# FFN input phase rescheduled: first two column groups split at the middle of the contraction, with partial sums kept in SBUF, and the modulation and affine work redistributed

A Trainium2 kernel in Tile, reviewed for correctness before it was run.

## The reference

~~~python
import math
import jax, jax.numpy as jnp
from jax import lax
import numpy as np
D_MODEL = 2048
BATCH = 1
SEQ = 256
DEPTH = 1
D_MIX = D_MODEL
D_MLSTM = D_MIX // 2
D_HGRN = D_MIX - D_MLSTM
M_HEADS = 4
M_DV = D_MLSTM // M_HEADS
M_DQK = M_DV // 2
H_HEADS = 8
H_DH = D_HGRN // H_HEADS
CONV_W = 4
CHUNK = 64
D_FF = int(math.ceil(8 * D_MODEL / 3 / 256)) * 256
N_MOD = 6
EPS = 1e-5
DEEPNORM_ALPHA = (2 * DEPTH) ** 0.25
DEEPNORM_BETA = (8 * DEPTH) ** -0.25
IN_COLS = (2 * M_HEADS * M_DQK,
           D_MLSTM,
           D_MLSTM,
           M_HEADS,
           M_HEADS,
           D_HGRN,
           D_HGRN,
           D_HGRN,
           D_HGRN)
D_IN = sum(IN_COLS)
SPLIT_IDX = tuple(int(s) for s in np.cumsum(IN_COLS)[:-1])
kernel_name = "hymba_mlstm_hgrn2_deepnorm_adaln"
def layer_norm(x, g, b):
    xf = x.astype(jnp.float32)
    mu = xf.mean(-1, keepdims=True)
    var = jnp.square(xf - mu).mean(-1, keepdims=True)
    return ((xf - mu) * lax.rsqrt(var + EPS)).astype(x.dtype) * g + b
def head_norm(h, w, center):
    hf = h.astype(jnp.float32)
    if center:
        hf = hf - hf.mean(-1, keepdims=True)
    hf = hf * lax.rsqrt(jnp.square(hf).mean(-1, keepdims=True) + EPS)
    return hf.reshape(h.shape[0], h.shape[1], -1) * w
def causal_dwconv(x, w, b):
    T = x.shape[1]
    xp = jnp.pad(x, ((0, 0), (CONV_W - 1, 0), (0, 0)))
    return sum(w[j] * xp[:, j:j + T] for j in range(CONV_W)) + b
def to_chunks(a):
    B, T = a.shape[:2]
    a = a.reshape((B, T // CHUNK, CHUNK) + a.shape[2:])
    return jnp.moveaxis(a, (1, 3), (0, 2))
def from_chunks(a):
    a = jnp.moveaxis(a, (0, 2), (1, 3))
    return a.reshape((a.shape[0], -1) + a.shape[3:])
def mlstm_chunkwise(q, k, v, ig, fg):
    f32 = jnp.float32
    B, T, H, dk = q.shape
    dv = v.shape[-1]
    q = q.astype(f32) * dk ** -0.5
    k = k.astype(f32)
    v = v.astype(f32)
    log_f = jax.nn.log_sigmoid(fg.astype(f32))
    ig = ig.astype(f32)
    causal = jnp.tril(jnp.ones((CHUNK, CHUNK), dtype=bool))
    def step(carry, xs):
        C_prev, n_prev, m_prev = carry
        qc, kc, vc, ic, lfc = xs
        b = jnp.cumsum(lfc, axis=-1)
        logD = jnp.where(causal, b[..., :, None] - b[..., None, :] + ic[..., None, :], -jnp.inf)
        m_inter = b + m_prev[..., None]
        m_t = jnp.maximum(m_inter, logD.max(-1))
        Dw = jnp.exp(logD - m_t[..., None])
        w_inter = jnp.exp(m_inter - m_t)
        S = jnp.einsum('bhtd,bhsd->bhts', qc, kc) * Dw
        num = jnp.einsum('bhts,bhsv->bhtv', S, vc) + w_inter[..., None] * jnp.einsum('bhtd,bhdv->bhtv', qc, C_prev)
        den = S.sum(-1) + w_inter * jnp.einsum('bhtd,bhd->bht', qc, n_prev)
        h = num / jnp.maximum(jnp.abs(den), jnp.exp(-m_t))[..., None]
        b_last = b[..., -1]
        log_w_end = b_last[..., None] - b + ic
        m_new = jnp.maximum(b_last + m_prev, log_w_end.max(-1))
        w_end = jnp.exp(log_w_end - m_new[..., None])
        decay = jnp.exp(b_last + m_prev - m_new)
        C_new = decay[..., None, None] * C_prev + jnp.einsum('bhs,bhsd,bhsv->bhdv', w_end, kc, vc)
        n_new = decay[..., None] * n_prev + jnp.einsum('bhs,bhsd->bhd', w_end, kc)
        return (C_new, n_new, m_new), h
    init = (jnp.zeros((B, H, dk, dv), f32), jnp.zeros((B, H, dk), f32), jnp.zeros((B, H), f32))
    xs = (to_chunks(q), to_chunks(k), to_chunks(v), to_chunks(ig), to_chunks(log_f))
    _, hs = lax.scan(step, init, xs)
    return from_chunks(hs)
def hgrn2_chunkwise(q, f_pre, i, lb):
    f32 = jnp.float32
    B, T, H, dh = q.shape
    q = jax.nn.silu(q.astype(f32))
    f_pre = f_pre.astype(f32)
    log_f = jnp.logaddexp(jnp.log(lb), jnp.log1p(-lb) + jax.nn.log_sigmoid(f_pre))
    k = (1.0 - lb) * jax.nn.sigmoid(-f_pre)
    v = i.astype(f32)
    causal = jnp.tril(jnp.ones((CHUNK, CHUNK), dtype=bool))[:, :, None]
    def step(S_prev, xs):
        qc, kc, vc, lfc = xs
        b = jnp.cumsum(lfc, axis=2)
        rel = jnp.where(causal, b[:, :, :, None, :] - b[:, :, None, :, :], -jnp.inf)
        A = jnp.einsum('bhtd,bhsd,bhtsd->bhts', qc, kc, jnp.exp(rel))
        o = jnp.einsum('bhts,bhsv->bhtv', A, vc) + jnp.einsum('bhtd,bhdv->bhtv', qc * jnp.exp(b), S_prev)
        b_last = b[:, :, -1:, :]
        S_new = jnp.exp(b_last[:, :, 0, :])[..., None] * S_prev + jnp.einsum('bhsd,bhsv->bhdv', kc * jnp.exp(b_last - b), vc)
        return S_new, o
    init = jnp.zeros((B, H, dh, dh), f32)
    xs = (to_chunks(q), to_chunks(k), to_chunks(v), to_chunks(log_f))
    _, os_ = lax.scan(step, init, xs)
    return from_chunks(os_)
def token_mixer(u, w_in, conv_w, conv_b, b_ig, b_fg, mnorm_w, hnorm_w, lb, w_out):
    B, T, _ = u.shape
    proj = u @ w_in
    qk_m, v_m, o_m, ig, fg, q_h, f_h, i_h, g_h = jnp.split(proj, SPLIT_IDX, axis=-1)
    qk_m = jax.nn.silu(causal_dwconv(qk_m, conv_w, conv_b))
    q_m, k_m = jnp.split(qk_m, 2, axis=-1)
    h_m = mlstm_chunkwise(q_m.reshape(B, T, M_HEADS, M_DQK), k_m.reshape(B, T, M_HEADS, M_DQK),
                          v_m.reshape(B, T, M_HEADS, M_DV), ig + b_ig, fg + b_fg)
    y_m = head_norm(h_m, mnorm_w, True) * jax.nn.sigmoid(o_m.astype(jnp.float32))
    shp = (B, T, H_HEADS, H_DH)
    h_h = hgrn2_chunkwise(q_h.reshape(shp), f_h.reshape(shp), i_h.reshape(shp), lb.reshape(H_HEADS, H_DH))
    y_h = head_norm(h_h, hnorm_w, False) * jax.nn.silu(g_h.astype(jnp.float32))
    y = jnp.concatenate([y_m, y_h], axis=-1).astype(u.dtype)
    return y @ w_out
def swiglu(u, w_gate, w_up, w_down):
    return (jax.nn.silu(u @ w_gate) * (u @ w_up)) @ w_down
def setup_inputs(seed: int = 0) -> dict:
    key = jax.random.key(seed)
    ks = jax.random.split(key, 24)
    n = jax.random.normal
    D = D_MODEL
    return {
        "x": n(ks[0], (BATCH, SEQ, D), jnp.float32),
        "c": n(ks[1], (BATCH, D), jnp.float32),
        "w_mod": n(ks[2], (DEPTH, D, N_MOD * D), jnp.float32) * (0.5 * D ** -0.5),
        "b_mod": 0.01 * n(ks[3], (DEPTH, N_MOD * D), jnp.float32),
        "w_in": n(ks[4], (DEPTH, D, D_IN), jnp.float32) * D ** -0.5,
        "conv_w": n(ks[5], (DEPTH, CONV_W, 2 * M_HEADS * M_DQK), jnp.float32) * CONV_W ** -0.5,
        "conv_b": 0.01 * n(ks[6], (DEPTH, 2 * M_HEADS * M_DQK), jnp.float32),
        "b_igate": 0.1 * n(ks[7], (DEPTH, M_HEADS), jnp.float32),
        "b_fgate": jnp.linspace(3.0, 6.0, M_HEADS, dtype=jnp.float32) + 0.1 * n(ks[8], (DEPTH, M_HEADS), jnp.float32),
        "mlstm_norm_w": 1.0 + 0.02 * n(ks[9], (DEPTH, D_MLSTM), jnp.float32),
        "hgrn_norm_w": 1.0 + 0.02 * n(ks[10], (DEPTH, D_HGRN), jnp.float32),
        "lb_logits": 0.1 * n(ks[11], (DEPTH, D_HGRN), jnp.float32),
        "w_out": n(ks[12], (DEPTH, D_MIX, D), jnp.float32) * (D_MIX ** -0.5 * DEEPNORM_BETA),
        "ln1_g": 1.0 + 0.02 * n(ks[13], (DEPTH, D), jnp.float32),
        "ln1_b": 0.01 * n(ks[14], (DEPTH, D), jnp.float32),
        "w_gate": n(ks[15], (DEPTH, D, D_FF), jnp.float32) * D ** -0.5,
        "w_up": n(ks[16], (DEPTH, D, D_FF), jnp.float32) * D ** -0.5,
        "w_down": n(ks[17], (DEPTH, D_FF, D), jnp.float32) * (D_FF ** -0.5 * DEEPNORM_BETA),
        "ln2_g": 1.0 + 0.02 * n(ks[18], (DEPTH, D), jnp.float32),
        "ln2_b": 0.01 * n(ks[19], (DEPTH, D), jnp.float32),
    }
def reference(x, c, w_mod, b_mod, w_in, conv_w, conv_b, b_igate, b_fgate, mlstm_norm_w, hgrn_norm_w,
              lb_logits, w_out, ln1_g, ln1_b, w_gate, w_up, w_down, ln2_g, ln2_b):
    p = jax.nn.softmax(lb_logits.astype(jnp.float32), axis=0)
    cs = jnp.cumsum(p, axis=0)
    lb_all = cs - cs[0:1]
    c_act = jax.nn.silu(c)
    for l in range(DEPTH):
        mod = c_act @ w_mod[l] + b_mod[l]
        sh1, sc1, g1, sh2, sc2, g2 = jnp.split(mod[:, None, :], N_MOD, axis=-1)
        u = x * (1.0 + sc1) + sh1
        y = token_mixer(u, w_in[l], conv_w[l], conv_b[l], b_igate[l], b_fgate[l],
                        mlstm_norm_w[l], hgrn_norm_w[l], lb_all[l], w_out[l])
        x = layer_norm(DEEPNORM_ALPHA * x + (1.0 + g1) * y, ln1_g[l], ln1_b[l])
        u = x * (1.0 + sc2) + sh2
        y = swiglu(u, w_gate[l], w_up[l], w_down[l])
        x = layer_norm(DEEPNORM_ALPHA * x + (1.0 + g2) * y, ln2_g[l], ln2_b[l])
    return x
_first_inputs = setup_inputs
def setup_inputs(seed=0):
    import zlib
    import numpy as np
    out = dict(_first_inputs(seed))
    spreads = {}
    factors = {'b_mod': 5.032,
     'conv_b': 8.0,
     'b_igate': 64.0,
     'mlstm_norm_w': 37.952,
     'hgrn_norm_w': 30.743,
     'ln1_b': 5.252,
     'ln2_g': 8.16,
     'ln2_b': 16.567}
    for name, (base, spread) in spreads.items():
        noise = np.random.default_rng([zlib.crc32(name.encode()), seed]).standard_normal(out[name].shape)
        drawn = base * np.exp(spread * noise) if base else spread * noise
        out[name] = __import__('jax').numpy.asarray(drawn.astype(out[name].dtype))
    for name, factor in factors.items():
        out[name] = (out[name] * factor).astype(out[name].dtype)
    return out
_narrow_inputs = setup_inputs
def setup_inputs(seed=0):
    out = dict(_narrow_inputs(seed))
    wider = {'mlstm_norm_w': 4.64, 'hgrn_norm_w': 4.18, 'ln2_g': 3.22, 'ln2_b': 3.23}
    for name, times in wider.items():
        mean = out[name].mean()
        out[name] = (mean + times * (out[name] - mean)).astype(out[name].dtype)
    return out
_drawn_inputs = setup_inputs
def setup_inputs(seed=0):
    import zlib
    import numpy as np
    out = dict(_drawn_inputs(seed))
    spreads = {}
    factors = {}
    for name, (base, spread) in spreads.items():
        noise = np.random.default_rng([zlib.crc32(name.encode()), seed]).standard_normal(out[name].shape)
        drawn = base * np.exp(spread * noise) if base else spread * noise
        out[name] = __import__('jax').numpy.asarray(drawn.astype(out[name].dtype))
    for name, factor in factors.items():
        out[name] = (out[name] * factor).astype(out[name].dtype)
    return out
~~~

## The kernel before

This version passed the check below.

Parts that the change does not touch are left out, as marked.

~~~python
import concourse.bass as bass
from concourse import mybir
F32 = mybir.dt.float32
F32R = mybir.dt.float32r
U8 = mybir.dt.uint8
AF = mybir.ActivationFunctionType
ALU = mybir.AluOpType
P = 128
T = 256
D = 2048
KT = D // P
DFF = 5632
FB = DFF // P
ALPHA = 2.0 ** 0.25
EPS = 1e-5
TINY = 2.0**-63
LOGMAX = 43.5
LEVELS = (2, 4, 8, 16, 32)
SECT = {"fq": 3080, "qk": 0, "i": 5128, "g": 6152, "v": 1024, "o": 2048}
ORDER = ("qk", "g", "i", "v")
def stages(*ends):
    out, done = [], {}
    for names, end in ends:
        for n in names.split():
            for i in range(1 if n == "fq" else 2):
                out.append((n, i, done.get((n, i), 0), end))
                done[n, i] = end
    return out
STAGES = stages(("fq qk g i v", 4), ("qk g i v", 8), ("fq qk g i v", 16), ("o", 16))
LAG = 0
FIRST = 34
MIX = (("qk g i", "first"), ("v", "second"), ("o", "p last n"))
NATIVE = ((), ())
PRI = dict(w=400, e=0, m=-200, c=2500)
SKEW = 14
PK = {}
_at = 0
for _n, _w in (("bmod", 96), ("cw", 32), ("cb", 8), ("mn", 8), ("hn", 8), ("lb", 8), ("l1g", 16), ("l1b", 16), ("l2g", 16), ("l2b", 16), ("big", 1), ("bfg", 1), ("c", 16)):
    PK[_n] = (_at, _at + _w)
    _at += _w
NPK = _at
NCST = 320
NMK = 384
PE_SECT = ()
DVE_SECT = ()
RATE = (0.45, 0.4, 0.5)
CFG = dict(big=10, med=10, wr=4, mr=2, wh=5, wl=5, s5=4, t=3, cm=2)
def win_plan():
    plan = []
    def cols(s, i, k0, n):
        c0 = SECT[s] + 512 * i
        for k in range(k0, k0 + n, 4):
            if s in "iv":
                plan.extend([(k, 2, c0, 512), (k + 2, 2, c0, 512)])
            else:
                plan.extend([(k, 4, c0, 256), (k, 4, c0 + 256, 256)])
    for s, i, k0, k1 in STAGES:
        if s == "fq":
            for k in range(k0, k1):
                for c in range(2):
                    plan.append((k, 1, SECT["fq"] + 1024 * c, 1024))
        else:
            cols(s, i, k0, k1 - k0)
    return plan
def build(nc, tc, d):
    from contextlib import ExitStack
    with ExitStack() as ctx:
        cst = ctx.enter_context(tc.tile_pool(name="cst", bufs=1))
        wr = ctx.enter_context(tc.tile_pool(name="wr", bufs=CFG["wr"]))
        wh = ctx.enter_context(tc.tile_pool(name="wh", bufs=CFG["wh"]))
        wl = ctx.enter_context(tc.tile_pool(name="wl", bufs=CFG["wl"]))
        mr = ctx.enter_context(tc.tile_pool(name="mr", bufs=CFG["mr"]))
        big = ctx.enter_context(tc.tile_pool(name="big", bufs=CFG["big"]))
        med = ctx.enter_context(tc.tile_pool(name="med", bufs=CFG["med"]))
        sm = ctx.enter_context(tc.tile_pool(name="sm", bufs=2))
        psp = ctx.enter_context(tc.tile_pool(name="psp", bufs=8, space=bass.MemoryType.PSUM))
        cnt = [0]
        def A(dt=F32, n=2048, name="a"):
            cnt[0] += 1
            return big.tile([P, n], dt, tag="a", name=f"{name}{cnt[0]}")
        def M(n=1024, name="m", dt=F32):
            cnt[0] += 1
            return med.tile([P, n], dt, tag="m", name=f"{name}{cnt[0]}")
        def ps():
            cnt[0] += 1
            return psp.tile([P, 512], F32, tag="ps", name=f"ps{cnt[0]}")
        def S(n, tag, p=P, bufs=None, dt=F32):
            cnt[0] += 1
            kw = {} if bufs is None else {"bufs": bufs}
            return sm.tile([p, n], dt, tag=tag, name=f"{tag}{cnt[0]}", **kw)
        sets = {AF.Exp: "natural_log_exp_and_others", AF.Ln: "natural_log_exp_and_others", AF.Silu: "silu_and_others", AF.Sigmoid: "sigmoid_and_others"}
        table = {"set": None, "load": None, "used": []}
        order = mybir.DependencyInfo(mybir.DependencyClass.NoSync, mybir.DependencyReason.DATA)
        def use_set(f):
            if table["set"] == sets[f]:
                return
            load = nc.scalar.preload_act_table_set(sets[f]).ins
            for i in table["used"]:
                tc.add_manual_dep(load, i.name, order, reason="table")
            table.update(set=sets[f], load=load, used=[])
        def act(out, in_, f, **kw):
            if f in sets:
                use_set(f)
            i = nc.scalar.activation(out, in_, f, **kw).ins
            if f in sets:
                tc.add_manual_dep(i, table["load"].name, order, reason="table")
                table["used"].append(i)
            return i
        tt = nc.vector.tensor_tensor
        ts = nc.vector.tensor_scalar
        stt = nc.vector.scalar_tensor_tensor
        mm = nc.tensor.matmul
        cb = cst.tile([P, D], F32, name="cb")
        nc.sync.dma_start(cb, d["c"].broadcast_to([P, D]))
        pk = cst.tile([P, NPK], F32, name="pk")
        nc.sync.dma_start(pk, d["pk"])
        kc = cst.tile([P, NCST], F32, name="kc")
        kr = cst.tile([P, 256], F32R, name="kr")
        mk = cst.tile([P, NMK], U8, name="mk")
# ... lines 120 to 122 left out
        eps = cst.tile([P, 1], F32, name="eps")
        nc.gpsimd.memset(eps, EPS)
        ones = {}
        for n in (128, 256):
            ones[n] = cst.tile([P, P], F32, name=f"ones{n}")
            nc.gpsimd.memset(ones[n], 1.0 / n)
        one = cst.tile([P, P], F32, name="one1")
        nc.gpsimd.memset(one, 1.0)
        for i in range(2):
            o = cb[:, 1024 * i : 1024 * i + 1024]
            act(o, o, AF.Silu)
        init = cst.tile([P, 96], F32, name="init")
        nc.vector.tensor_copy(init, pc("bmod", 0, 96))
        for s in (1, 2, 4, 5):
            ts(init[:, 16 * s : 16 * s + 16], pc("bmod", 16 * s, 16), 1.0, None, ALU.add)
        ca = cst.tile([P, 16], F32, name="ca")
        act(ca, pc("c", 0, 16), AF.Silu)
        modc = cst.tile([P, 96], F32, name="modc")
        def mod(j):
            t = mr.tile([P, D], F32, tag="m", name=f"m{j}")
            nc.sync.dma_start(t, d["wmod"][j])
            table["mod"] = nc.vector.tensor_tensor_reduce(t, t, cb, 1.0, init[:, j : j + 1], ALU.mult, ALU.add, modc[:, j : j + 1]).ins
            yield
        def run(gen):
            for _ in gen:
                pass
        def mod_pe(i, s):
            acc = psp.tile([P, 512], F32, tag="ps", name=f"mp{s}")
            for k in range(KT):
                t = mr.tile([P, 2048], F32, tag="m", name=f"mk{s}_{k}")
                nc.sync.dma_start(t, d["wmk"][KT * i + k])
                for j in range(4):
                    mm(acc[32 * j : 32 * j + 32, :], ca[:, k : k + 1].broadcast_to([P, 32]), t[:, 512 * j : 512 * j + 512], start=k == 0, stop=k == KT - 1, tile_position=(0, 32 * j), skip_group_check=True)
                if k < KT - 1:
                    yield
            row = S(512, "s5", bufs=CFG["s5"])
            act(row, acc, AF.Copy)
            o = ps()
            for j in range(4):
                nc.tensor.transpose(o[:, P * j : P * j + P], row[:, P * j : P * j + P], ident)
            for j in range(4):
                c = slice(16 * s + j, 16 * s + 16, 4)
                tt(modc[:, c], o[:, P * j : P * j + P : 32], init[:, c], ALU.add)
            yield
        def col(s, k):
            return modc[:, 16 * s + k : 16 * s + k + 1]
        def wtile(src, n=2048, cut=1024):
            for a in range(0, n, cut):
                m = min(cut, n - a)
                cnt[0] += 1
                r = wr.tile([P, 1024], F32, tag="w", name=f"wr{cnt[0]}")
                nc.sync.dma_start(r[:, :m], src[a // cut][:, :m])
                h = wh.tile([P, 1024], F32R, tag="h", name=f"wh{cnt[0]}")
                l = wl.tile([P, 1024], F32R, tag="l", name=f"wl{cnt[0]}")
                with tc.high_priority(PRI["w"]):
                    act(h[:, :m], r[:, :m], AF.Copy)
                    tt(l[:, :m], r[:, :m], h[:, :m].bitcast(F32), ALU.subtract)
                yield h, l
        def wraw(src):
            for a in range(2):
                cnt[0] += 1
                r = wr.tile([P, 1024], F32, tag="w", name=f"wr{cnt[0]}")
                nc.sync.dma_start(r, src[a])
                yield r, None
        def gN(bank, w, nk, n, u, k0, first, last):
            for b in range(n // P):
                o = bank[:, b * T : b * T + T]
                for k in range(nk):
                    mm(o, w[:, k * n + b * P : k * n + b * P + P], kt(u, k0 + k), start=first and k == 0 and b == 0, stop=last and k == nk - 1, skip_group_check=True)
        def split(hi, lo, src):
            act(hi, src, AF.Copy)
            tt(lo, src, hi.bitcast(F32), ALU.subtract)
        def pair(n):
            return [A(F32R, name=f"{n}h{i}") for i in range(2)], [A(F32R, name=f"{n}l{i}") for i in range(2)]
# ... lines 197 to 201 left out
        def gB(banks, h, l, nk, n, uh, ul, k0, first, last):
            for b in range(n // P):
                o = banks[b // 2][:, (b % 2) * T : (b % 2) * T + T]
                for k in range(nk):
                    wsl = slice(k * n + b * P, k * n + b * P + P)
                    st = first and k == 0 and b % 2 == 0
                    en = last and k == nk - 1
                    mm(o, h[:, wsl], kt(uh, k0 + k), start=st, stop=False, skip_group_check=True)
                    mm(o, h[:, wsl], kt(ul, k0 + k), start=False, stop=False, skip_group_check=True)
                    mm(o, l[:, wsl], kt(uh, k0 + k), start=False, stop=en, skip_group_check=True)
        def gA(banks, h, l, nk, n, uh, ul, k0, first, last):
            for t in range(2):
                o = banks[t][:, :n]
                for k in range(nk):
                    w = slice(k * n, k * n + n)
                    a = kt(uh, k0 + k)[:, t * P : t * P + P]
                    b = kt(ul, k0 + k)[:, t * P : t * P + P]
                    mm(o, a, h[:, w], start=first and k == 0, stop=False, skip_group_check=True)
                    mm(o, a, l[:, w], start=False, stop=False, skip_group_check=True)
                    mm(o, b, h[:, w], start=False, stop=last and k == nk - 1, skip_group_check=True)
        uh, ul = pair("u")
        xt = {}
# ... lines 224 to 231 left out
        def evac(g, s, i, b):
            if s == "fq":
                o = acc["q" if i < 4 else "f"][:, (i % 4) * 512 : (i % 4) * 512 + 512]
            elif s in "iv":
                o = acc[s][:, i[1] * 1024 + i[0] * 512 : i[1] * 1024 + i[0] * 512 + 512]
            else:
                o = acc[s][:, i * 512 : i * 512 + 512]
            with tc.high_priority(PRI["e"]):
                if g == 0:
                    act(o, b, AF.Copy)
                else:
                    tt(o, b, o, ALU.add)
        wi = [0]
        def next_win():
# ... lines 246 to 250 left out
        def lower_bound():
            e, pr = lbt[:, 0:8], lbt[:, 8:16]
            tt(e, pc("lb", 0, 8), pc("lb", 0, 8), ALU.subtract)
            act(e, e, AF.Exp)
            nc.vector.reciprocal(pr, e)
            tt(pr, pr, e, ALU.mult)
            tt(lb, pr, pr, ALU.subtract)
            ts(oml, lb, -1.0, 1.0, ALU.mult, ALU.add)
        todo = [k for k in range(KT) for _ in range(3)]
        def prep(n):
            while len(todo) > 3 * (KT - n):
                k = todo.pop(0)
                w = len(todo) % 3
                if w == 2:
                    run(mod(16 + k))
                elif w == 1:
                    run(mod(k))
                else:
                    make_u(k)
        def fq_part(k0, k1):
            banks = [ps() for _ in range(8)]
            for k in range(k0, k1):
                prep(k + 1)
                if k == 3:
# ... lines 275 to 277 left out
                    nc.vector.tensor_copy(mk, mf)
                    act(kr[:, 0:P], ident, AF.Copy)
                    act(kr[:, P:], kc[:, 192:320], AF.Copy)
                for c, (h, l) in enumerate(next_win()):
                    gB(banks[4 * c : 4 * c + 4], h, l, 1, 1024, uh, ul, k, k == k0, k == k1 - 1)
                    yield
            if k1 == KT:
                next(ga)
            for i in range(8):
                evac(k0, "fq", i, banks[i])
        def tile_part(s, i, k0, k1):
            banks = [ps(), ps()]
            prep(k1)
            for k in range(k0, k1, 4):
                for c, (h, l) in enumerate(next_win()):
                    if s in "iv":
                        gA(banks, h, l, 2, 512, uh, ul, k + 2 * c, k == k0 and c == 0, k == k1 - 4 and c == 1)
                    else:
                        gB(banks[c : c + 1], h, l, 4, 256, uh, ul, k, k == k0, k == k1 - 4)
                    yield
            for j in range(2):
                evac(k0, s, (i, j) if s in "iv" else 2 * i + j, banks[j])
        def part(s, i, k0, k1):
            return fq_part(k0, k1) if s == "fq" else tile_part(s, i, k0, k1)
        def work(st):
            return sum((k1 - k0) * (4 if s == "fq" else 1) for s, i, k0, k1 in st)
        gt = {}
        def gates():
            raw = M(576, name="wg")
            nc.sync.dma_start(raw, d["wg"])
            h = wh.tile([P, 1024], F32R, tag="h", name="wgh")[:, :576]
            l = wl.tile([P, 1024], F32R, tag="l", name="wgl")[:, :576]
            with tc.high_priority(PRI["w"]):
                split(h, l, raw)
            o = psp.tile([P, 512], F32, tag="ps", name="gps")
            for k in range(KT):
                w = slice(36 * k, 36 * k + 36)
                mm(o[:36, :T], h[:, w], kt(uh, k), start=k == 0, stop=False, skip_group_check=True)
                mm(o[:36, :T], h[:, w], kt(ul, k), start=False, stop=False, skip_group_check=True)
                mm(o[:36, :T], l[:, w], kt(uh, k), start=False, stop=k == KT - 1, skip_group_check=True)
            yield
            r0, r1 = M(name="grow")[:4], M(name="grow")[:4]
            row = lambda i: (r0 if i < 4 else r1)[:, (i % 4) * T : (i % 4) * T + T]
            act(row(0), o[:4, :T], AF.Identity, bias=pc("big")[:4])
            act(row(1), o[32:36, :T], AF.Identity, bias=pc("bfg")[32:36])
# ... lines 323 to 326 left out
            nc.gpsimd.memset(row(3), 1.0)
            nc.vector.tensor_tensor_scan(row(4), row(3), row(1), 0.0, ALU.mult, ALU.add)
            tt(row(0), row(0), row(4), ALU.subtract)
            nc.vector.tensor_tensor_scan(row(5), row(3), row(0), 0.0, ALU.mult, ALU.max)
# ... lines 331 to 360 left out
        def hgrn(hf):
            W = 1024
# ... lines 363 to 387 left out
            G = q
            tt(G, q, f, ALU.mult)
            AT = A4 = None
            for li, c in enumerate((1, 2, 4, 8, 16, 32, 64)):
# ... lines 392 to 414 left out
                if c == 32:
                    AT = [M(768, name="AT") for _ in range(2)]
# ... lines 417 to 461 left out
        def mlstm_p():
            qk = acc["qk"]
            gt["pr"] = [M(768, name="pr") for _ in range(2)]
            for h in range(4):
# ... lines 466 to 477 left out
                mm(s[:, T : T + P], k[:, P:T], q[:, P:T], start=True, stop=True, skip_group_check=True)
                stt(pr, s[:, :384], P ** -0.5, pr, ALU.mult, ALU.mult)
                yield
        def b2(ap):
# ... lines 482 to 484 left out
        def mlstm_n():
# ... lines 486 to 488 left out
            for i in range(2):
                for n in (2 * i, 2 * i + 1, 4 + 2 * i, 5 + 2 * i):
                    act(v8[:, n], v8[:, n], AF.Copy, accum_out=vs[:, n : n + 1])
                    ts(vs[:, n : n + 1], vs[:, n : n + 1], -1.0 / 256, None, ALU.mult)
                    act(v8[:, n], v8[:, n], AF.Identity, bias=vs[:, n : n + 1])
                yield
            for h in range(4):
# ... lines 496 to 516 left out
                mm(dn[:, :T], ones[256], sq[:, T:], start=False, stop=True, skip_group_check=True)
                tt(r2, dn[:, :T], r2, ALU.mult)
                act(r2, r2, AF.Ln, bias=eps)
                stt(ld, ld, 2.0, r2, ALU.mult, ALU.add)
                act(ld, ld, AF.Exp, scale=-0.5)
                tt(d3(hh), d3(nm), b2(ld), ALU.mult)
                yield
        def hgrn_f():
# ... lines 525 to 527 left out
        def mlstm_f():
            yy["h0"], yy["l0"] = A(F32R, name="yh"), A(F32R, name="yl")
            for b in range(8):
                o = slice(b * T, b * T + T)
                stt(gt["hm"][:, o], gt["hm"][:, o], pc("mn", b), O[:, o], ALU.mult, ALU.mult)
                if b % 2:
                    o = slice(b * T - T, b * T + T)
                    split(yy["h0"][:, o], yy["l0"][:, o], gt["hm"][:, o])
        def step(gen):
            return next(gen, 0) is None
        from itertools import chain
        gt["x"] = 0
        order2 = list(range(32, 48)) + [j + k for k in range(KT) for j in (64, 48)]
        modq = (None for j in order2[:FIRST] for _ in mod(j))
        credit = [0.0]
        def mods_some(a):
            credit[0] += a
            while credit[0] >= 1:
                credit[0] -= 1
                next(modq, 0)
# ... lines 548 to 575 left out
        def second():
            yield from conv()
            act(acc["g"], acc["g"], AF.Silu)
            yield
        def last():
# ... lines 581 to 583 left out
        PLAN = [(a.split(), chain(*[gens[x][0] for x in b.split()]), sum(gens[x][1] for x in b.split())) for a, b in MIX]
        V = acc["v"]
        for names, gen, n in PLAN:
            sts = [st for st in tail if st[0] in names]
            if names == ["o"]:
                acc["o"] = A(name="o") if "o" not in acc else acc["o"]
            steps = sum((st[3] - st[2]) // 2 for st in sts)
            c = 0.0
            for st in sts:
                for _ in part(*st):
                    c += n / steps
                    while c >= 1:
                        c -= 1
                        step(gen)
                    mods_some(RATE[1 if names == ["o"] else 0])
            run(gen)
        O = acc["o"]
        if sum(map(len, NATIVE)) < 8:
# ... lines 602 to 609 left out
        def bcast(s):
            o = A(name="bc")
            for c in range(4):
                bank = ps()
                for j in range(4):
                    nc.tensor.transpose(bank[:, P * j : P * j + P], col(s, 4 * c + j).broadcast_to([P, P]), ident)
                act(o[:, 512 * c : 512 * c + 512], bank, AF.Copy)
            return o
        def w1(src, spare=False):
            cnt[0] += 1
            r = wr.tile([P, 1024], F32, tag="w", name=f"wr{cnt[0]}")
# ... lines 621 to 623 left out
            else:
                h = wh.tile([P, 1024], F32R, tag="h", name=f"wh{cnt[0]}")
                l = wl.tile([P, 1024], F32R, tag="l", name=f"wl{cnt[0]}")
            with tc.high_priority(PRI["w"]):
                act(h, r, AF.Copy)
                table["low"] = tt(l, r, h.bitcast(F32), ALU.subtract).ins
            return h, l
        def three(banks, h, l, a, b, first, last):
            for i, o in enumerate(banks):
                w = slice(512 * i, 512 * i + 512)
# ... lines 634 to 638 left out
        st = [S(24, f"st{t}", bufs=1) for t in range(2)]
        def resid(t, c, bank, gate, scale):
            w = slice(512 * c, 512 * c + 512)
            m = S(512, "s5", bufs=CFG["s5"])
            tt(m, bank, gate[:, w], ALU.mult)
            if scale is None:
                tt(z[t][:, w], z[t][:, w], m, ALU.add)
            else:
                stt(z[t][:, w], z[t][:, w], scale, m, ALU.mult, ALU.add)
        def stat(t, c):
            nc.vector.bn_stats(st[t][:, 6 * c : 6 * c + 6], z[t][:, 512 * c : 512 * c + 512])
# ... lines 650 to 660 left out
        sc = cst.tile([P, 32], F32, name="sc")
        Ac, Bc = sc[:, 0:16], sc[:, 16:32]
        banks = {}
        for part in (1, 0):
            for c in range(4):
                if part:
                    banks[c] = [ps(), ps()]
                tiles = []
                skew = part == 0 and c == 3
                for p in range(4):
                    tiles.append(w1(d["wo"][16 * (1 - part) + 4 * c + p]))
                    if part or c < 3:
                        mods_some(RATE[2])
                    if not skew:
                        for t in range(2):
                            for j in range(2):
                                k = 8 * part + 2 * p + j
                                w = slice(512 * j, 512 * j + 512)
                                three([banks[c][t]], tiles[-1][0][:, w], tiles[-1][1][:, w], half(yh, k, t), half(yl, k, t), part == 1 and k == 8, part == 0 and k == 7)
                if skew:
                    for t in range(2):
                        for p in range(4):
                            for j in range(2):
                                k = 2 * p + j
                                w = slice(512 * j, 512 * j + 512)
                                three([banks[c][t]], tiles[p][0][:, w], tiles[p][1][:, w], half(yh, k, t), half(yl, k, t), False, k == 7)
                if part == 0:
                    for t in range(2):
                        with tc.high_priority(PRI["c"] - 500 * t):
                            resid(t, c, banks[c][t], G1, ALPHA)
                            stat(t, c)
        run(modq)
        late = order2[FIRST:]
        def some(n):
            for _ in range(n):
                if late:
                    run(mod(late.pop(0)))
                    after(table["mod"], normed[1])
        def affine1(c):
            w = slice(4 * c, 4 * c + 4)
            tt(Ac[:, w], pc("l1g", 4 * c, 4), modc[:, 64 + 4 * c : 68 + 4 * c], ALU.mult)
            tt(Bc[:, w], pc("l1b", 4 * c, 4), modc[:, 64 + 4 * c : 68 + 4 * c], ALU.mult)
            tt(Bc[:, w], Bc[:, w], modc[:, 48 + 4 * c : 52 + 4 * c], ALU.add)
        with tc.high_priority(PRI["c"] + 500):
            affine1(0)
            affine1(1)
        u2h = [M(name="u2h", dt=F32R) for _ in range(4)]
        u2l = [M(name="u2l", dt=F32R) for _ in range(4)]
        def u2(tiles, k, t):
            return tiles[k // 4][:, (k % 4) * T + t * P : (k % 4) * T + t * P + P]
        def norm1(t):
            mu, rs = norm(t)
            for c in range(4):
                w = slice(512 * c, 512 * c + 512)
                table["norm"] = ts(z[t][:, w], z[t][:, w], mu, rs, ALU.subtract, ALU.mult).ins
        def after(i, first):
            tc.add_manual_dep(i, first.name, order, reason="late")
        zt = {}
        def turn(t, c):
            bank = ps()
            for j in range(4):
                nc.tensor.transpose(bank[:, P * j : P * j + P], z[t][:, 512 * c + P * j : 512 * c + P * j + P], ident)
            if c < 2:
                zt[t, c] = bank
                return
            if t == 0:
                zt[c] = M(name="zt")
            zt[t, c] = zt[c][:, 512 * t : 512 * t + 512]
            act(zt[t, c], bank, AF.Copy)
        def make_u2(t, c):
            u = S(512, "s5", bufs=CFG["s5"])
            for j in range(4):
                k = 4 * c + j
                w = slice(P * j, P * j + P)
                act(u[:, w], zt[t, c][:, w], AF.Identity, scale=Ac[:, k : k + 1], bias=Bc[:, k : k + 1])
            def part(x):
                return x[c].rearrange("p (k t) -> p k t", t=T)[:, :, t * P : t * P + P]
            u3 = u.rearrange("p (k t) -> p k t", t=P)
            act(part(u2h), u3, AF.Copy)
            tt(part(u2l), u3, part(u2h).bitcast(F32), ALU.subtract)
        NG = DFF // 512
        hid = {}
        rows = {}
        def spill(name):
            o = A(name="bc")
            i = nc.sync.dma_start(o, d[name].broadcast_to([P, D])).ins
            after(i, table["load_w"])
            return o
        def swi(g, t, gate, up):
            s = S(512, "s5", bufs=CFG["s5"])
            act(s, gate, AF.Silu)
            tt(s, s, up, ALU.mult)
            rows[g, t] = s
        def flip(g):
            hd = A(F32R, name="hid")
            hid[g] = hd
            for b in range(2):
                bank = ps()
                for t in range(2):
                    for j in range(2):
                        nc.tensor.transpose(bank[:, j * T + t * P : j * T + t * P + P], rows[g, t][:, (2 * b + j) * P : (2 * b + j) * P + P], ident)
                w = slice(512 * b, 512 * b + 512)
                split(hd[:, w], hd[:, 1024 + 512 * b : 1536 + 512 * b], bank)
        def hslice(k, t, lo):
            a = 1024 * lo + (k % 4) * T + t * P
            return hid[k // 4][:, a : a + P]
        def ffn_in(gs):
            bk = {(g, t, i): ps() for t in range(2) for g in gs for i in range(2)}
            held = {}
            def block(k, t):
                for g in gs:
                    h, l = held[k, g]
                    three([bk[g, t, 0], bk[g, t, 1]], h, l, u2(u2h, k, t), u2(u2l, k, t), k == 0, k == KT - 1)
            return bk, held, block
        with tc.high_priority(PRI["c"]):
            norm1(0)
            for c in range(4):
                turn(0, c)
                if c < 2:
                    make_u2(0, c)
        normed = [table["norm"]]
        with tc.high_priority(PRI["c"] - 500):
            norm1(1)
        normed.append(table["norm"])
        use_set(AF.Silu)
        tc.add_manual_dep(table["load"], table["var"].name, order, reason="table")
        bk, held, block = ffn_in((0, 1))
        for k in range(2):
            for g in range(2):
                held[k, g] = w1(d["wf"][g * KT + k])
                if k or g:
                    after(table["low"], normed[0])
            block(k, 0)
        with tc.high_priority(PRI["c"] - 500):
            for c in range(4):
                turn(1, c)
                if c < 2:
                    make_u2(1, c)
        for k in range(2):
            block(k, 1)
        for k in range(2, KT):
            for g in range(2):
                held[k, g] = w1(d["wf"][g * KT + k])
            for t in range(2):
                block(k, t)
            some(2)
            for c in (2, 3):
                if k == 4 * c - 4:
                    some(max(0, len(late) - 8 * (3 - c)))
                    affine1(c)
                    make_u2(0, c)
                    make_u2(1, c)
        pend = []
        for g in range(2):
            for t in range(2):
                swi(g, t, bk[g, t, 0], bk[g, t, 1])
            pend.append(g)
        Ag, Ab = spill("l1g"), spill("l1b")
        def affine(t, c):
            w = slice(512 * c, 512 * c + 512)
            after(stt(z[t][:, w], z[t][:, w], ALPHA, Ag[:, w], ALU.mult, ALU.mult).ins, table["low"])
            stt(z[t][:, w], Ab[:, w], ALPHA, z[t][:, w], ALU.mult, ALU.add)
        mods = list(range(80, 96))
        fix = [(t, c) for t in range(2) for c in range(4)]
        def up_to(gs):
            for g in gs:
                bk, held, block = ffn_in((g,))
                for k in range(KT):
                    held[k, g] = w1(d["wf"][g * KT + k])
                    for t in range(2):
                        block(k, t)
                    if k == 2:
                        while pend:
                            flip(pend.pop(0))
                    if k % 4 == 3 and mods:
                        run(mod(mods.pop(0)))
                    if k % 8 == 7 and fix:
                        affine(*fix.pop(0))
                for t in range(2):
                    swi(g, t, bk[g, t, 0], bk[g, t, 1])
                pend.append(g)
        def down(k0, k1, G, last):
            for c in range(4):
                bk = [ps(), ps()]
                held = {}
                skew = SKEW if last and c == 3 else 0
                def pair(k, t):
                    for j in range(2):
                        w = slice(512 * j, 512 * j + 512)
                        three([bk[t]], held[k][0][:, w], held[k][1][:, w], hslice(k + j, t, 0), hslice(k + j, t, 1), k + j == k0, k + j == k1 - 1)
                for k in range(k0, k1, 2):
                    held[k] = w1(d["wd"][22 * c + k // 2], k >= k1 - skew and (k - k1) % 4 == 0)
                    if k < k1 - skew:
                        for t in range(2):
                            pair(k, t)
                    if k == k0 + 4:
                        while pend:
                            flip(pend.pop(0))
                for t in range(2):
                    for k in range(k1 - skew, k1, 2):
                        pair(k, t)
                    with tc.high_priority(PRI["c"] if last and c == 3 else 0):
                        resid(t, c, bk[t], G, None)
                        if last:
                            stat(t, c)
                    if last and c == 3:
                        finish(t)
        def finish(t):
            mu, rs = norm(t)
            for c in range(4):
                w = slice(512 * c, 512 * c + 512)
                stt(z[t][:, w], z[t][:, w], mu, Lg[:, w], ALU.subtract, ALU.mult)
                stt(z[t][:, w], z[t][:, w], rs, Lb[:, w], ALU.mult, ALU.add)
                nc.sync.dma_start(d["out"][t][:, w], z[t][:, w])
        up_to(range(2, 6))
        G2 = bcast(5)
        down(0, 24, G2, False)
        up_to(range(6, NG))
        use_set(AF.Exp)
        Lg, Lb = spill("l2g"), spill("l2b")
        down(24, 44, G2, True)
def lay(x, c, w_mod, b_mod, w_in, conv_w, conv_b, b_igate, b_fgate, mlstm_norm_w, hgrn_norm_w, lb_logits, w_out, ln1_g, ln1_b, w_gate, w_up, w_down, ln2_g, ln2_b):
    import numpy as np
    def tile(w, k0, nk, c0, n):
        return w[k0 * P : (k0 + nk) * P, c0 : c0 + n].reshape(nk, P, n).transpose(1, 0, 2).reshape(P, nk * n)
    def cols(v):
        return v.reshape(-1, P).T
    def few(v, at):
        return np.concatenate([np.zeros((at, 1), np.float32), v.reshape(-1, 1), np.zeros((P - at - v.size, 1), np.float32)])
    wm, wi, wo, wg, wu, wd = w_mod[0], w_in[0], w_out[0], w_gate[0], w_up[0], w_down[0]
    a = {}
    a["c"] = c.reshape(1, D)
    a["wmod"] = np.ascontiguousarray(wm.T).reshape(96, P, D)
    a["wmk"] = np.concatenate([wm[:, s * D : s * D + D].reshape(KT, P, D) for s in PE_SECT] or [wm[:1, :1].reshape(1, 1, 1)])
    a["x"] = x[0].T.reshape(4, 4, P, T).transpose(0, 2, 1, 3).reshape(4, P, 1024)
    a["pk"] = np.concatenate(
        [cols(b_mod), cols(conv_w), cols(conv_b), cols(mlstm_norm_w), cols(hgrn_norm_w), cols(lb_logits), cols(ln1_g), cols(ln1_b), cols(ln2_g), cols(ln2_b), few(b_igate, 0), few(b_fgate, 32), cols(c)],
        axis=1,
    )
    pl = win_plan()
    a["win"] = np.stack([np.concatenate([tile(wi, *p), tile(wi, *q)], axis=1) for p, q in zip(pl[::2], pl[1::2])])
    z = np.zeros((D, 28), np.float32)
    a["wg"] = tile(np.concatenate([wi[:, 3072:3076], z, wi[:, 3076:3080]], axis=1), 0, KT, 0, 36)
    a["wo"] = np.stack([tile(wo, 8 * part + 2 * p, 2, 512 * i, 512) for part in (1, 0) for i in range(4) for p in range(4)])
    a["wf"] = np.stack([np.concatenate([tile(wg, k, 1, 512 * g, 512), tile(wu, k, 1, 512 * g, 512)], axis=1) for g in range(DFF // 512) for k in range(KT)])
    a["wd"] = np.stack([tile(wd, k, 2, 512 * c, 512) for c in range(4) for k in range(0, FB, 2)])
    a["xr"] = x[0].reshape(2, P, D)
    for n, v in (("l1g", ln1_g), ("l1b", ln1_b), ("l2g", ln2_g), ("l2b", ln2_b)):
        a[n] = v.reshape(1, D)
    kc = np.zeros((P, NCST), np.float32)
    s = np.arange(P)
    kc[:, 0:128] = np.eye(P)
    kc[:, 128:192] = (s[:, None] % 64) == np.arange(64)[None, :]
    kc[:, 192:320] = np.where(s[:, None] <= s[None, :], 0.0, -1e30)
    a["kc"] = kc
    mk = np.zeros((P, NMK), np.float32)
    for i, cc in enumerate((1, 2, 4, 8, 16, 32)):
        ss, t = (s % 64)[:, None], np.arange(64)[None, :]
        mk[:, 64 * i : 64 * i + 64] = (ss // (2 * cc) == t // (2 * cc)) & (ss % (2 * cc) < cc) & (t % (2 * cc) >= cc)
    a["mk"] = mk
# ... lines 921 to 923 left out
def kernel(**inputs):
    import numpy as np
    import concourse.bacc as bacc
    import concourse.tile as tile
    from concourse.bass_utils import run_bass_kernel_spmd as run
    arrays = lay(**{k: np.asarray(v) for k, v in inputs.items()})
    nc = bacc.Bacc("TRN2", target_bir_lowering=False, num_devices=1, dynamic_dma_scratch_size=1024)
    d = {k: nc.dram_tensor(f"in_{k}", v.shape, mybir.dt.from_np(v.dtype), kind="ExternalInput").ap() for k, v in arrays.items()}
    d["out"] = nc.dram_tensor("out_0", (2, P, D), F32, kind="ExternalOutput").ap()
    with tile.TileContext(nc) as tc:
        build(nc, tc, d)
    r = run(nc, [{f"in_{k}": v for k, v in arrays.items()}], core_ids=[0])
    o = r.results[0]["out_0"]
    return np.ascontiguousarray(o.reshape(1, T, D))
~~~

## The change

The first FFN column groups should not have to wait for the second half of the normalised, modulated activations. Groups 0 and 1 run over k = 0..7 and their gate and up partial sums are copied to SBUF. Groups 2 and 3 then run over the full depth while the remaining activation columns are prepared, after which groups 0 and 1 finish k = 8..15 and add the kept sums. Modulation rows, flips and residual affine steps are respaced so that they still finish before their consumers.

~~~diff
--- before.py
+++ after.py
@@ -42,9 +42,9 @@
 NCST = 320
 NMK = 384
 PE_SECT = ()
 DVE_SECT = ()
-RATE = (0.45, 0.4, 0.5)
+RATE = (0.45, 0.4, 0.6)
 CFG = dict(big=10, med=10, wr=4, mr=2, wh=5, wl=5, s5=4, t=3, cm=2)
 def win_plan():
     plan = []
     def cols(s, i, k0, n):
@@ -745,12 +745,18 @@
             o = A(name="bc")
             i = nc.sync.dma_start(o, d[name].broadcast_to([P, D])).ins
             after(i, table["load_w"])
             return o
-        def swi(g, t, gate, up):
+        def swi(g, t, gate, up, kept=None):
             s = S(512, "s5", bufs=CFG["s5"])
-            act(s, gate, AF.Silu)
-            tt(s, s, up, ALU.mult)
+            if kept is None:
+                act(s, gate, AF.Silu)
+                tt(s, s, up, ALU.mult)
+            else:
+                tt(s, gate, kept[0], ALU.add)
+                act(s, s, AF.Silu)
+                tt(kept[1], up, kept[1], ALU.add)
+                tt(s, s, kept[1], ALU.mult)
             rows[g, t] = s
         def flip(g):
             hd = A(F32R, name="hid")
             hid[g] = hd
@@ -763,15 +769,15 @@
                 split(hd[:, w], hd[:, 1024 + 512 * b : 1536 + 512 * b], bank)
         def hslice(k, t, lo):
             a = 1024 * lo + (k % 4) * T + t * P
             return hid[k // 4][:, a : a + P]
-        def ffn_in(gs):
+        def ffn_in(gs, k0=0, k1=KT):
             bk = {(g, t, i): ps() for t in range(2) for g in gs for i in range(2)}
             held = {}
             def block(k, t):
                 for g in gs:
                     h, l = held[k, g]
-                    three([bk[g, t, 0], bk[g, t, 1]], h, l, u2(u2h, k, t), u2(u2l, k, t), k == 0, k == KT - 1)
+                    three([bk[g, t, 0], bk[g, t, 1]], h, l, u2(u2h, k, t), u2(u2l, k, t), k == k0, k == k1 - 1)
             return bk, held, block
         with tc.high_priority(PRI["c"]):
             norm1(0)
             for c in range(4):
@@ -797,31 +803,72 @@
                 if c < 2:
                     make_u2(1, c)
         for k in range(2):
             block(k, 1)
-        for k in range(2, KT):
-            for g in range(2):
+        def load(gs, k):
+            for g in gs:
                 held[k, g] = w1(d["wf"][g * KT + k])
+        def skewed(gs, k0):
+            for t in range(2):
+                for k in (k0, k0 + 1):
+                    if t == 0:
+                        load(gs, k)
+                    block(k, t)
+                yield t
+        kept = {(g, t): A(name="kept")[:, 0:2048] if t == 0 else None for g in range(2) for t in range(2)}
+        for g in range(2):
+            o = kept[g, 0]
+            for t in range(2):
+                kept[g, t] = (o[:, 1024 * t : 1024 * t + 512], o[:, 1024 * t + 512 : 1024 * t + 1024])
+        for k in range(2, 6):
+            load((0, 1), k)
             for t in range(2):
                 block(k, t)
-            some(2)
+            some(1)
+        for t in skewed((0, 1), 6):
+            for g in range(2):
+                for i in range(2):
+                    act(kept[g, t][i], bk[g, t, i], AF.Copy)
+            some(1)
+        bk, held, block = ffn_in((2, 3))
+        for _ in skewed((2, 3), 0):
+            some(1)
+        for k in range(2, 14):
+            load((2, 3), k)
+            for t in range(2):
+                block(k, t)
+            some(1)
             for c in (2, 3):
                 if k == 4 * c - 4:
                     some(max(0, len(late) - 8 * (3 - c)))
                     affine1(c)
                     make_u2(0, c)
                     make_u2(1, c)
         pend = []
+        for t in skewed((2, 3), 14):
+            for g in (2, 3):
+                swi(g, t, bk[g, t, 0], bk[g, t, 1])
+        pend += [2, 3]
+        mods = list(range(80, 96))
         for g in range(2):
+            bk, held, block = ffn_in((g,), 8)
+            for k in range(8, KT):
+                load((g,), k)
+                for t in range(2):
+                    block(k, t)
+                if k == 10:
+                    while pend:
+                        flip(pend.pop(0))
+                if k % 2:
+                    run(mod(mods.pop(0)))
             for t in range(2):
-                swi(g, t, bk[g, t, 0], bk[g, t, 1])
+                swi(g, t, bk[g, t, 0], bk[g, t, 1], kept[g, t])
             pend.append(g)
         Ag, Ab = spill("l1g"), spill("l1b")
         def affine(t, c):
             w = slice(512 * c, 512 * c + 512)
             after(stt(z[t][:, w], z[t][:, w], ALPHA, Ag[:, w], ALU.mult, ALU.mult).ins, table["low"])
             stt(z[t][:, w], Ab[:, w], ALPHA, z[t][:, w], ALU.mult, ALU.add)
-        mods = list(range(80, 96))
         fix = [(t, c) for t in range(2) for c in range(4)]
         def up_to(gs):
             for g in gs:
                 bk, held, block = ffn_in((g,))
@@ -833,9 +880,9 @@
                         while pend:
                             flip(pend.pop(0))
                     if k % 4 == 3 and mods:
                         run(mod(mods.pop(0)))
-                    if k % 8 == 7 and fix:
+                    if k % 4 == 3 and fix:
                         affine(*fix.pop(0))
                 for t in range(2):
                     swi(g, t, bk[g, t, 0], bk[g, t, 1])
                 pend.append(g)
@@ -871,9 +918,9 @@
                 w = slice(512 * c, 512 * c + 512)
                 stt(z[t][:, w], z[t][:, w], mu, Lg[:, w], ALU.subtract, ALU.mult)
                 stt(z[t][:, w], z[t][:, w], rs, Lb[:, w], ALU.mult, ALU.add)
                 nc.sync.dma_start(d["out"][t][:, w], z[t][:, w])
-        up_to(range(2, 6))
+        up_to(range(4, 6))
         G2 = bcast(5)
         down(0, 24, G2, False)
         up_to(range(6, NG))
         use_set(AF.Exp)
~~~

## The check

The check is the build for the chip, then a run in the instruction-level simulator with its race detector on. The run must end, and the outputs must be finite and agree with the reference within bounds. The ways it can end:

A. it passes
B. a data race: two accesses to the same memory (SBUF, PSUM or DRAM) that nothing orders, a PSUM bank conflict among them
C. a semaphore race: a wait that different increments can meet, or an increment or clear that is not ordered with a wait and can change what the wait sees
D. deadlock or hang: instructions wait on each other for ever, whether the build finds the cycle, the simulator stops, or the run times out
E. NaN or inf turns up in an output or on the way
F. wrong values: finite, but they differ from the reference by more than the check allows
G. a read of memory that was never written or still holds another tile's data, or an access out of bounds
H. the build refuses the kernel: no space, an operand or instruction that the hardware rules do not allow, or a check of the builder such as low-precision accumulation
I. the chip stops the program with an error

## The review, before the run

**Contraction coverage.** Groups 0 and 1 take k = 0, 1 in the old prologue, 2..5 in the loop and 6, 7 in `skewed((0, 1), 6)`. `ffn_in((g,), 8)` takes 8..15 with `k == k0` restarting the bank. Groups 2 and 3 take 0, 1, then 2..13, then 14, 15. Every k occurs once, and the weight index `g * KT + k` is unchanged.

**Closures.** `load` and `skewed` look up `held` and `block` in `build` at call time. Each generator is exhausted before the next `bk, held, block = ffn_in(...)`, so no block uses another group's banks.

**Activation readiness.** k = 0..7 needs only `u2h[0]` and `u2h[1]`, made in the `turn` loops. Column block 2 is made at k = 4 of the (2, 3) pass and first used at k = 8. Block 3 is made at k = 8 and used at k = 12.

**Modulation columns.** `late` holds 48 - 34 = 14 entries, for k = 9..15. Four are consumed in k = 2..5, two in the skewed end and two in the skewed start, leaving 6. After k = 2, 3, 4 there are 3 left, so columns 9..11 are ready for `affine1(2)`. The list is empty by k = 7, before `affine1(3)`. For 80..95, the odd k of 8..15 give 4 per group, so 8, and `up_to(range(4, 6))` gives 8 more. All 16 precede `bcast(5)`. `RATE[2]` only moves work ahead of `run(modq)`, and an exhausted `modq` is harmless.

**PSUM slots (8).** The (0, 1) pass holds all eight banks. The t = 0 copies free four before (2, 3) first writes its t = 0 banks, and the t = 1 copies free the rest before its t = 1 banks. `swi` frees the (2, 3) banks the same way. Groups 0 and 1 hold four each, leaving room for `flip`.

**Weight slots (5 + 5).** A skewed pair holds 2 k × 2 groups = 4 high and 4 low tiles. Their last readers, the t = 1 blocks, precede any load that needs a fifth release.

**The `s5` tag (4).** `rows` for groups 2 and 3 take four. Nothing else asks until `swi(0, ...)`, and the flips at k = 10 release them first. Afterwards two are pending at a time, and in code order a flip releases them before two new ones are made.

**The `a` tag (10).** z takes 2 and kept takes 2, then hid2 and hid3 make 6. hid0 replaces kept0. Once kept1 is dead, Ag and Ab bring the count to 7, hid1 to 8, hid4 to 9 and G2 to at most 10. `fix` has 8 entries, and `k % 4 == 3` over two groups gives 8, so Ag and Ab are dead before hid5. Each allocation fits in code order, so no slot deadlock follows. The `m` tag still holds 4 + 4 + 2.

**Kept buffers.** Each tile is 2048 wide: offset 1024·t holds gate, then up at +512. All four quarters are written by `act(kept[g, t][i], bk[g, t, i], AF.Copy)` before use. Tile orders the copy after the matmuls and the add after the copy.

**Operands and numerics.** `tt(s, gate, kept[0], ALU.add)` and `tt(kept[1], up, kept[1], ALU.add)` each have one PSUM input, within the one-PSUM-input limit stated on the Trainium skill's PSUM page. All are fp32 and start at partition 0. The result is silu(sum of gates) times the sum of ups, with only fp32 reassociation. Copy needs no table switch.

**Least trusted place.** `bk, held, block = ffn_in((0, 1))` still has `k1 = KT`, so the first pass ends at k = 7 without `stop`. Those banks are then read and later restarted. The PSUM page of the Trainium skill says the last-matmul flag has no observable effect and that a synchronised mid-group read is allowed. The next users open with `start` and overwrite. A builder or simulator group check could object, but every visible matmul passes `skip_group_check=True`. The body of `three` is partly left out, so this is likely rather than proven for its matmuls.

Chances: A 86, B 2, C 1, D 4, E 1, F 2, G 2, H 2, I 0.

Forecast: A

## The result

The version passed the check. It also gave the right result on a Trainium2 chip.

## An earlier try

An earlier version of this change deadlocked:

~~~text
DeadlockException: Deadlock detected!
Tile hid554_7117 (needed by I-7123, InstActivation from kernel.py::104) is waiting for a slot of tag 'a' of pool 'big' (bufs=10); all of that tag's slots are held by bc489_6359, bc490_6361, bc544_7036, hid467_6093, hid470_6108, hid498_6421, hid501_6436, hid526_6765, z300_4240, z301_4241.
Tile wh597_7726 (needed by I-7728, InstActivation from kernel.py::104) is waiting for a slot of tag 'h' of pool 'wh' (bufs=5); all of that tag's slots are held by wh564_7260, wh565_7278, wh580_7484, wh581_7502, wh596_7708.
Tile wr605_7804 (needed by I-7805, InstDMACopy from kernel.py::621) is waiting for a slot of tag 'w' of pool 'wr' (bufs=4); all of that tag's slots are held by wr597_7724, wr602_7750, wr603_7768, wr604_7786.
If the tiles on a line above must be live at the same time, raise bufs= for their tag or give some of them another tag.
  line 979, in kernel: with tile.TileContext(nc) as tc:
~~~

From that version to this one:

~~~diff
--- before.py
+++ after.py
@@ -842,51 +842,52 @@
                     some(max(0, len(late) - 8 * (3 - c)))
                     affine1(c)
                     make_u2(0, c)
                     make_u2(1, c)
         pend = []
         for t in skewed((2, 3), 14):
             for g in (2, 3):
                 swi(g, t, bk[g, t, 0], bk[g, t, 1])
         pend += [2, 3]
-        bk, held, block = ffn_in((0, 1), 8)
-        for _ in skewed((0, 1), 8):
-            pass
-        while pend:
-            flip(pend.pop(0))
-        for k in range(10, 14):
-            load((0, 1), k)
+        mods = list(range(80, 96))
+        for g in range(2):
+            bk, held, block = ffn_in((g,), 8)
+            for k in range(8, KT):
+                load((g,), k)
+                for t in range(2):
+                    block(k, t)
+                if k == 10:
+                    while pend:
+                        flip(pend.pop(0))
+                if k % 2:
+                    run(mod(mods.pop(0)))
             for t in range(2):
-                block(k, t)
-        for t in skewed((0, 1), 14):
-            for g in range(2):
                 swi(g, t, bk[g, t, 0], bk[g, t, 1], kept[g, t])
-        pend += [0, 1]
+            pend.append(g)
         Ag, Ab = spill("l1g"), spill("l1b")
         def affine(t, c):
             w = slice(512 * c, 512 * c + 512)
             after(stt(z[t][:, w], z[t][:, w], ALPHA, Ag[:, w], ALU.mult, ALU.mult).ins, table["low"])
             stt(z[t][:, w], Ab[:, w], ALPHA, z[t][:, w], ALU.mult, ALU.add)
-        mods = list(range(80, 96))
         fix = [(t, c) for t in range(2) for c in range(4)]
         def up_to(gs):
             for g in gs:
                 bk, held, block = ffn_in((g,))
                 for k in range(KT):
                     held[k, g] = w1(d["wf"][g * KT + k])
                     for t in range(2):
                         block(k, t)
                     if k == 2:
                         while pend:
                             flip(pend.pop(0))
                     if k % 4 == 3 and mods:
                         run(mod(mods.pop(0)))
-                    if k % 8 == 7 and fix:
+                    if k % 4 == 3 and fix:
                         affine(*fix.pop(0))
                 for t in range(2):
                     swi(g, t, bk[g, t, 0], bk[g, t, 1])
                 pend.append(g)
         def down(k0, k1, G, last):
             for c in range(4):
                 bk = [ps(), ps()]
                 held = {}
                 skew = SKEW if last and c == 3 else 0
~~~

## Which parts matter

Each of these was run through the same check:

- the change without its part at lines 46 to 46 (from `RATE = (0.45, 0.4, 0.5)`) of the kernel before: passed the check
- the change without its part at lines 773 to 773 (from `three([bk[g, t, 0], bk[g, t, 1]], h, l, u2(u2h, k, t), u2(u2l, k, t), `) of the kernel before: read memory that it had not written, or went out of bounds ("RuntimeError: Attempt to read data for psum tensor ps455_6013 (id: 149) accessed memory that's potentially conflicting with /   - ps407_5359 (line 86, ")

## Why

**The `a` tag (10 slots), decided by the earlier try.** Both versions shorten the first range to `up_to(range(4, 6))`. The earlier one kept `if k % 8 == 7 and fix`, which gives two affines per group and so four of eight before `down(0, 24, G2, False)`.

Counting the name counter from hid467 places the tiles:
- hid467 and hid470 are the flips of groups 2 and 3.
- bc489 and bc490 are Ag and Ab.
- hid498, hid501 and hid526 are the flips of groups 0, 1 and 4.
- bc544 is G2.
- hid554 is the flip of group 5, at `k == k0 + 4` of the first c in `down`.

With the two z tiles, ten are held, and all come before hid554 in code. The four affines that would have freed Ag and Ab come after it, in `up_to(range(6, NG))`. Each is tied by `after(..., table["low"])` to a later weight split.

That weight stream was itself stuck. wh564/565 and wh580/581 are the k = 20 and 22 tiles of c = 0 and 1, and wh596 is the k = 20 tile of c = 2. Their matmuls read `hid[5]`. wh597, the k = 22 tile of c = 2, waits behind them, so the circle closes.

Now `if k % 4 == 3 and fix` gives 4 × 2 = 8. G2 brings the tag to 2 + 2 + 5 + 1 = 10. Ag and Ab can then be freed, so hid5 has a slot. The earlier pass structure with the new pace, or the new structure with the old pace, was not run. By the count, the old pace alone would refill the tag.

**Modulation rows 80..95.** The same shorter range gives only eight of sixteen in `up_to(range(4, 6))`. `if k % 2: run(mod(mods.pop(0)))` supplies the other eight. In the earlier try `bcast(5)` would have come in code before rows 88..95 were made. That is a second fault which the build's deadlock hid (not run).

**The second-half banks, decided by the run with line 773 left as before.** With `k == 0` as the start condition, a pass over 8..15 never starts its bank. The simulator refused the read of ps455, "potentially conflicting with" ps407. By the same counter ps455 is `bk[0, 0, 0]` of `ffn_in((0,), 8)`, and ps407 is group 2's first bank at t = 0. `k == k0` opens the bank afresh, and the kept sum is added only in `swi`.

**Reading before `stop`.** The first (0, 1) pass ends at k = 7 with `k1 = KT`, so `stop` never comes. The passing run shows that check and chip accept this. The run with line 773 restored does not test it, because that pass has the same flags either way.

**Kept tiles and `s5`.** `act(kept[g, t][i], bk[g, t, i], AF.Copy)` fills all four quarters before `swi` reads them, and Tile orders the two. The four rows of groups 2 and 3 fill `s5`. The flips at `k == 10` empty it before `swi(0, ...)`, and they can find banks because `ffn_in((g,), 8)` takes only four.

**`RATE`.** The run without it passed. `run(modq)` drains what is left either way.

**Not settled.** Whether the per-group split of the second half was needed at all is not shown. The reported deadlock does not name PSUM or `s5`.

## On a chip

The version gave the right result on a Trainium2 chip. Further inputs and repeated runs are not shown. The simulator's refusal matters for the near miss: the Trainium skill's PSUM page says that a matmul without the first flag adds wherever old bits are set and raises no error, so a missing `k == k0` could give silently wrong sums on the chip (not run there).

## The review in hindsight

The forecast was right, and the deciding step was the slot count of the `a` tag: "`fix` has 8 entries, and `k % 4 == 3` over two groups gives 8, so Ag and Ab are dead before hid5." That is exactly the place where the earlier try deadlocked, and the review also saw that G2 takes the tag to at most ten.

The count of rows 80..95, "All 16 precede `bcast(5)`", closed the other consequence of the shorter range. Its remark that `k == k0` restarts the bank named the line whose removal made the simulator refuse a read.

The least trusted place, reading the first pass without `stop`, was harmless. The review was right to rest it on the PSUM rule and `skip_group_check=True`, and to say that the body of `three` was not fully visible. One gap is small: it did not note that the old spacing would leave Ag and Ab alive at hid5, with the tag full.

## What to carry to other kernels

When a change shortens a loop that also carries side work, recount everything paced by that loop: how many steps now run before the consumer, and which buffers stay alive until the last step. Here one shortened range halved both the affine steps and the modulation rows, and the affine shortfall kept Ag and Ab in two of ten slots when the next flip needed one.
When an accumulation is cut in two and the first part's sum is kept elsewhere, check that the start condition falls on each part's own first index, and that no other open group shares the bank and quadrants which that start clears. A condition left at `k == 0` lets the second part run into a bank with the earlier tile's state.
